# A change to a kernel

A Trainium2 kernel in raw Bass. Each change is traced through the code before it is run; then its result is given, and at the end why.

## The inputs

From the reference program:

~~~python
D_MODEL = 1024
BATCH = 1
SEQ = 256
DEPTH = 2
N_MIXERS = 4
ALPHA = (2 * DEPTH) ** 0.25
BETA = (8 * DEPTH) ** -0.25
LN_EPS = 1e-5
ML_HEADS = 4
ML_DV = D_MODEL // ML_HEADS
ML_DK = ML_DV // 2
ML_CHUNK = 64
ML_IN = 2 * ML_HEADS * ML_DK + 2 * D_MODEL + 4 * ML_HEADS
GLA_HEADS = 4
GLA_DK = D_MODEL // 2 // GLA_HEADS
GLA_DV = D_MODEL // GLA_HEADS
GLA_RANK = 16
GLA_TAU = 16.0
GLA_CHUNK = 32
GLA_IN = 2 * GLA_HEADS * GLA_DK + 2 * D_MODEL + 2 * GLA_RANK
LRU_WIDTH = D_MODEL
LRU_BLOCKS = 4
LRU_BW = LRU_WIDTH // LRU_BLOCKS
CONV_WIDTH = 4
LRU_C = 8.0
LRU_IN = 2 * LRU_WIDTH
MLA_HEADS = 8
MLA_NOPE = 128
MLA_ROPE = 64
MLA_DV = 128
MLA_Q_RANK = 384
MLA_KV_RANK = 256
MLA_IN = MLA_Q_RANK + MLA_KV_RANK + MLA_ROPE
ROPE_THETA = 10000.0
Q_BLOCK = 128
N_EXPERTS = 16
EXPERT_FF = 1024
CAPACITY_FACTOR = 2
N_MLSTM = (DEPTH - 0 + N_MIXERS - 1) // N_MIXERS
N_GLA = (DEPTH - 1 + N_MIXERS - 1) // N_MIXERS
N_LRU = (DEPTH - 2 + N_MIXERS - 1) // N_MIXERS
HEAD_DIM = 64
def setup_inputs(seed=0):
    out = dict(first_inputs(seed))
    for name, value in second_inputs(seed + 1).items():
        if name != "x":
            out[name + "_2"] = value
    for name, value in third_inputs(seed + 2).items():
        if name != "x":
            out[name + "_3"] = value
    return out
def setup_inputs(seed=0):
    import zlib
    import numpy as np
    out = dict(_drawn_inputs(seed))
    spreads = {}
    factors = {'mlstm_norm_g': 3.41,
     'gla_norm_g': 3.893,
     'l0_norm_g_2': 4.005,
     'l0_nsa_gate_b_2': 5.298,
     'l0_cmp_pe_k_2': 8.0,
     'mem_norm_g_2': 8.0,
     'pool_scale_3': 2.822,
     'c_w_in_3': 5.794,
     'c_w_out_3': 5.714,
     'rel_bias_3': 8.0,
     'final_norm_3': 2.789}
    for name, (base, spread) in spreads.items():
        noise = np.random.default_rng([zlib.crc32(name.encode()), seed]).standard_normal(out[name].shape)
        drawn = base * np.exp(spread * noise) if base else spread * noise
        out[name] = jnp.asarray(drawn.astype(out[name].dtype))
    for name, factor in factors.items():
        out[name] = (out[name] * factor).astype(out[name].dtype)
    return out
~~~

## The kernel

This version passes the check below. Parts that the changes do not touch are left out, as marked.

~~~python
import math
from contextlib import ExitStack, contextmanager
import numpy as np
import concourse.bass as bass
from concourse import mybir
F32 = mybir.dt.float32
F32R = mybir.dt.float32r
I32 = mybir.dt.int32
ALU = mybir.AluOpType
ACT = mybir.ActivationFunctionType
AX = mybir.AxisListType.X
P = 128
T = 256
TT = T // P
D = 1024
DC = D // P
BANK = 512
SLOT = 2048
PIECE = SLOT // 2
SLOTS = 12
# ... lines 21 to 34 left out
E, CAP, FF = 16, 2 * T // 16, 1024
QUADS = E * CAP // P
EQ = P // CAP
# ... lines 38 to 41 left out
FFC = D_FF // P
# ... lines 43 to 95 left out
class Machine:
    def __init__(self, nc, ctx, consts):
# ... lines 98 to 102 left out
        plan = [("weight_ring", SLOTS * SLOT), ("arena", ARENA), ("work", WORK), ("xT", 2 * DC * T), ("x", TT * D),
# ... lines 104 to 110 left out
        self.ring = self.place("weight_ring", [P, SLOTS, SLOT])
        self.ring_r = self.place("weight_lows", [P, RING, SLOT], F32R, self.at["weight_ring"])
        self.highs_r = self.place("weight_highs", [P, HIGHS, PIECE], F32R, self.at["weight_ring"] + 4 * RING * SLOT)
        self.arena = self.place("arena", [P, ARENA])
        self.arena_r = self.place("arena_halves", [P, ARENA], F32R, self.at["arena"])
        self.work = self.place("work", [P, WORK])
        self.work_r = self.place("work_halves", [P, WORK], F32R, self.at["work"])
        self.xT = self.place("xT", [P, DC, T])
        self.xT_r = self.place("xT_halves", [P, DC, 2, T], F32R, self.at["xT"])
        self.x_permuted = self.place("x_permuted", [P, TT, DC, P], F32, self.at["xT"] + 4 * DC * T)
        self.x = self.place("x", [P, TT, D])
        self.cst = self.place("constants", [P, cols])
        self.small = self.place("small", [P, 768])
        self.small_i = self.place("small_integers", [P, 2], I32)
        self.keep = self.work[:, 4608:5120]
        self.ps = ctx.enter_context(nc.psum_tensor("accumulators", [P, 8, BANK], F32))
# ... lines 127 to 136 left out
        self.slot_loaded = [ctx.enter_context(nc.semaphore(f"slot{i}_loaded")) for i in range(SLOTS)]
        self.used = ctx.enter_context(nc.semaphore("weights_used"))
# ... lines 139 to 153 left out
        self.router = self.small[:, 228:228 + DC * CAP].rearrange("p (c e) -> p c e", c=DC)
# ... lines 155 to 163 left out
    def place(self, name, shape, dt=F32, offset=None):
        return self.nc.alloc_sbuf_tensor_at(name, shape, dt, offset=self.at[name] if offset is None else offset)
# ... lines 166 to 169 left out
    def add_unit(self, stream, u, parts, sizes):
        slots = range(RING) if sizes else range(SLOTS)
        slot = min(slots, key=lambda i: (self.free_at[i], i))
        after = self.free_at[slot]
        self.loads[slot] += 16 * len(parts)
# ... lines 175 to 185 left out
        if not sizes:
            self.use_count += 1
            if slot >= RING:
                for q in (2 * (slot - RING), 2 * (slot - RING) + 1):
                    after = max(after, self.high_free[q])
                    self.high_free[q] = self.use_count
        self.free_at[slot] = self.use_count
        self.units.append((stream, u, after, None))
        return slot, self.loads[slot], self.use_count, pieces
    def add_pair(self, stream, u):
# ... lines 196 to 198 left out
        slot = 2 * min(range(SLOTS // 2), key=lambda i: (max(free(2 * i), free(2 * i + 1)), i))
        after = [free(k) for k in (slot, slot + 1)]
        if after[0] < after[1] and u < SPLITS:
            self.units += [(stream, u, after[k], k) for k in range(2)]
            self.loads[slot] += 32
        else:
            self.units.append((stream, u, max(after), None))
            self.loads[slot] += 16
        first, end = stream.ends(u)
        self.use_count = max(self.use_count, end)
        for k, at in ((slot, first), (slot + 1, end)):
# ... lines 210 to 213 left out
        return slot, self.loads[slot], end, []
    def add_extra(self, stream, u):
        k = self.extras % len(self.extra_loaded)
        self.extras += 1
        self.use_count = stream.ends(u)[1]
        return k, 16 * len(EXTRA_HOMES[k]) * ((self.extras - 1) // len(self.extra_loaded) + 1), self.use_count, []
    def extra_homes(self, k):
        flat = {"arena": self.arena, "xT": self.xT.rearrange("p c n -> p (c n)")}
        return [(flat[name][:, at:at + n * D], n) for name, at, n in EXTRA_HOMES[k]]
    def load_units(self, sp, used):
        while self.issued < len(self.units) and self.units[self.issued][2] <= used:
            stream, u, after, part = self.units[self.issued]
            if after > 0:
                sp.wait_ge(self.used, after)
# ... lines 228 to 234 left out
    def highs(self, act, end):
        while self.highs_made < min(end, len(self.pieces)):
# ... lines 237 to 239 left out
            if p.after > 0:
                act.wait_ge(self.used, p.after)
# ... lines 242 to 296 left out
        entries, before = self.entries, self.stages - 1
# ... lines 298 to 329 left out
class Piece:
    def __init__(self, n, stream, unit, start, size, buffer, after):
        self.n, self.stream, self.unit, self.start, self.size, self.buffer, self.after = n, stream, unit, start, size, buffer, after
    def raw(self):
        return self.stream.slot(self.unit)[:, self.start:self.start + self.size]
# ... lines 335 to 340 left out
class Stream:
    def __init__(self, m, units, sizes=(), pairs=0, extra=()):
# ... lines 343 to 345 left out
        for u, parts in enumerate(units):
            if u in extra:
                slot, full, end, pieces = m.add_extra(self, u)
            elif u < pairs:
                slot, full, end, pieces = m.add_pair(self, u)
            else:
                slot, full, end, pieces = m.add_unit(self, u, parts, sizes[u] if sizes else ())
            self.slots.append(slot)
# ... lines 354 to 357 left out
    def slot(self, u):
        if u < self.pairs:
            return self.m.ring[:, self.slots[u]:self.slots[u] + 2, :].rearrange("p k n -> p (k n)")
        return self.m.ring[:, self.slots[u], :]
    def ends(self, u):
# ... lines 363 to 365 left out
    def load(self, sp, u, part=None):
# ... lines 367 to 370 left out
        for place, src in self.parts[u]:
            sp.dma_start(place(self.slot(u)), src).then_inc(self.m.slot_loaded[self.slots[u]], 16)
    def part(self, u, c):
        if u in self.extra:
            for home, n in self.m.extra_homes(self.slots[u]):
                if c < n:
                    return home[:, c * D:(c + 1) * D]
                c -= n
        return self.slot(u)[:, c * D:(c + 1) * D]
    def load_extra(self, sp, u):
        (_, src), = self.parts[u]
        c = 0
        for home, n in self.m.extra_homes(self.slots[u]):
            sp.dma_start(home, src[:, c * D:(c + n) * D]).then_inc(self.m.extra_loaded[self.slots[u]], 16)
# ... lines 385 to 387 left out
    def wait_loaded(self, eng, u):
        if u in self.extra:
            eng.wait_ge(self.m.extra_loaded[self.slots[u]], self.full[u])
        else:
            eng.wait_ge(self.m.slot_loaded[self.slots[u]], self.full[u])
    def wait_used(self, eng, u):
        eng.wait_ge(self.m.used, self.end[u])
# ... lines 395 to 400 left out
class ColumnStream(Stream):
    def __init__(self, m, w, columns):
        units, sizes, self.first, self.per, self.step, self.widths = [], [], [], [], [], []
        wv = w.rearrange("(c p) n -> p c n", p=P)
        for pieces in columns:
# ... lines 406 to 414 left out
            for c in range(0, DC, per):
                at, parts = 0, []
                for col, n in pieces:
                    parts.append((lambda slot, at=at, n=n, per=per, width=width: slot[:, 0:per * width].rearrange("p (c n) -> p c n", c=per)[:, :, at:at + n],
# ... lines 419 to 432 left out
    def end_chunk(self, ins, u, c):
        if c % self.step[u] == self.step[u] - 1:
            ins.then_inc(self.m.used, 1)
    def wait_done(self, eng, u):
        self.wait_used(eng, self.first[u] + DC // self.per[u] - 1)
def rows_stream(m, w, rows):
    wv = w.rearrange("(c p) n -> p c n", p=P)
    units = [[(lambda slot: slot.rearrange("p (c n) -> p c n", c=2), wv[:, c:c + 2, :])] for c in range(0, rows // P, 2)]
    return Stream(m, units, [(PIECE, PIECE)] * len(units))
def expert_stream(m, wg, wu, wd):
# ... lines 443 to 449 stand in the diff
    return stream
def ffn_stream(m, wg, wu):
    ws = [w.rearrange("(c p) n -> p c n", p=P) for w in (wg, wu)]
    units = [[(lambda slot: slot.rearrange("p (c n) -> p c n", c=DC), w[:, :, u * T:(u + 1) * T])] for u in range(D_FF // T) for w in ws]
    return Stream(m, units, [(PIECE, PIECE)] * len(units))
# ... lines 455 to 457 left out
        last = pe.matmul(out, left[a], right[b], start=(start and i == 0), stop=(stop and i == 2), **kw)
# ... lines 459 to 471 left out
class RmsTail:
    def __init__(self, m, scratch, gain=None, final=None, rows=None, out=None, eps=1e-6):
        self.m, self.gain, self.final, self.rows, self.out, self.eps = m, gain, final, rows, out, eps
        self.diagonal = [scratch[:, t * P:(t + 1) * P] for t in range(TT)]
        self.sums = m.small[:, 0:8].rearrange("p (r t h) -> p r t h", r=2, t=TT)
# ... lines 477 to 481 left out
    def half(self, t, h):
        return self.m.x[:, t, h * BANK:(h + 1) * BANK]
# ... lines 484 to 513 left out
    def scalar(self, act, s):
        gain = self.m.columns[self.gain] if self.gain is not None else None
        def square(t, h):
            act.wait_ge(s["residual"], 2 * t + h + 1)
            act.activation(self.spare(t, h), self.half(t, h), ACT.Square, scale=D ** -0.5, accum_out=self.sums[:, 0, t, h:h + 1]).then_inc(s["squares"], 1)
        def square_again(t):
            act.wait_ge(s["normed"], t + 1)
            for h in range(2):
                act.activation(self.spare(t, h), self.half(t, h), ACT.Square, scale=D ** -0.5, accum_out=self.sums[:, 1, t, h:h + 1]).then_inc(s["again"], 1)
# ... lines 523 to 551 left out
    def vector(self, dve, s, acc, add, last):
# ... lines 553 to 557 left out
        def factor(r, t):
# ... lines 559 to 563 left out
            dve.tensor_scalar(f, self.sums[:, r, t, 0:1], self.sums[:, r, t, 1:2], self.eps, ALU.add, ALU.add).then_inc(s["mean_ready"], 1)
# ... lines 565 to 604 left out
class LateTail(RmsTail):
# ... lines 606 to 639 left out
    def scalar(self, act, s):
# ... lines 641 to 644 left out
        def square(r, t, h, done, counted):
            act.wait_ge(done, 2 * t + h + 1)
            act.activation(self.junk(t, h), self.half(t, h), ACT.Square, scale=D ** -0.5, accum_out=self.sums[:, r, t, h:h + 1]).then_inc(counted, 1)
# ... lines 648 to 673 left out
    def vector(self, dve, s, acc, add, last):
# ... lines 675 to 681 left out
        def normed(t):
            dve.wait_ge(s["squares"], 2 * t + 2)
            f = self.rstd[:, 0, t:t + 1]
            dve.tensor_scalar(f, self.sums[:, 0, t, 0:1], self.sums[:, 0, t, 1:2], self.eps, ALU.add, ALU.add).then_inc(s["mean_ready"], 1)
# ... lines 686 to 688 left out
            for h in range(2):
                x = self.half(t, h)
                dve.scalar_tensor_tensor(x, x, f, self.rows[:, h * BANK:(h + 1) * BANK], ALU.mult, ALU.mult).then_inc(s["normed"], 1)
# ... lines 692 to 700 left out
        sums = self.sums[:, 0 if self.final is None else 1]
        dve.wait_ge(s["squares"] if self.final is None else s["again"], 2 * TT)
        dve.scalar_tensor_tensor(self.factor, sums[:, :, 0], self.eps, sums[:, :, 1], ALU.add, ALU.add).then_inc(s["mean_ready"], 1)
# ... lines 704 to 718 left out
class LnTail:
    def __init__(self, m, layer, i, norm, into, scratch=None, eps=1e-5):
        self.m, self.norm, self.into, self.scratch, self.eps = m, norm, into, scratch, eps
        self.rows = m.norm_rows[i]
        self.g, self.b = (m.columns[f"{k}_{layer}{i}"] for k in ("ln_g", "ln_b"))
        self.stats = m.small[:, 0:24].rearrange("p (t h k) -> p t h k", t=TT, h=2)
# ... lines 725 to 728 left out
        if into == "router":
            flat = m.x_permuted.rearrange("p t c n -> p (t c n)")
            self.names = ("answered", "residual", "stats", "aggregates", "var_ready", "std_ready", "factors", "shift_ready", "turned", "vector_moved",
# ... lines 732 to 741 left out
    names = ("answered", "residual", "stats", "aggregates", "var_ready", "std_ready", "factors", "shift_ready", "vector_normed",
             "scalar_normed", "turned", "vector_moved", "scalar_moved", "logits", "shifted", "warmed", "parts", "parts_moved")
    rms_names = ("squared", "squares_summed", "mean_of_squares", "root_of_mean", "factored")
    def half(self, t, h):
        return self.m.x[:, t, h * BANK:(h + 1) * BANK]
    def place(self, t, h):
        return self.m.ps[:, 2 * t + h, :]
# ... lines 749 to 757 left out
    def route(self, pe, s):
# ... lines 759 to 768 left out
        for r in range(2):
# ... lines 770 to 773 left out
            for j in range(4):
                c = 4 * r + j
                last = pe.matmul(m.ps[j * CAP:(j + 1) * CAP, 0, 0:T], m.router[:, c, :], m.xT[:, c, :],
                                 start=(r == 0), stop=(r == 1), tile_position=(0, j * CAP))
# ... lines 778 to 805 left out
    def scalar(self, act, s):
# ... lines 807 to 810 left out
        def normed(t, h):
            act.wait_ge(s["shift_ready"], t + 1)
            act.activation(self.half(t, h), self.place(t, h), ACT.Identity, scale=self.rstd[:, t:t + 1],
# ... lines 814 to 854 left out
    def centre(self, dve, s):
        link, sums = self.link, self.m.ps[:, 4, 0:2 * E]
        dve.wait_ge(s["router_summed"], 1)
        link(dve.tensor_copy(self.offset, sums[:, E:2 * E]))
        dve.scalar_tensor_tensor(self.weights, bview(sums[:, 0:E], 1, DC), -1.0 / D, self.weights, ALU.mult, ALU.add).then_inc(s["router_centred"], 1)
# ... lines 860 to 872 left out
    def normed(self, dve, s, residual=None):
        m = self.m
        aggregates = chain(dve, s["aggregates"])
        factors = chain(dve, s["factors"])
        def piece(t, h):
            residual(t, h).then_inc(s["residual"], 1)
        def stat(t, h):
            if self.into == "router":
# ... lines 881 to 887 stand in the diff
            dve.wait_ge(s["stats"], 2 * t + 2)
            aggregates(dve.bn_aggr(self.mv[:, t, :], self.stats[:, t, :, :]))
            dve.tensor_scalar(self.rstd[:, t:t + 1], self.mv[:, t, 1:2], self.eps, None, ALU.add).then_inc(s["var_ready"], 1)
        def factor(t):
            dve.wait_ge(s["std_ready"], t + 1)
            factors(dve.reciprocal(self.rstd[:, t:t + 1], self.rstd[:, t:t + 1]))
            dve.scalar_tensor_tensor(self.shift[:, t:t + 1], self.mv[:, t, 0:1], -1.0, self.rstd[:, t:t + 1], ALU.mult,
                                     ALU.mult).then_inc(s["shift_ready"], 1)
        if self.into == "router":
            piece(0, 0)
            stat(0, 0)
            piece(0, 1)
            stat(0, 1)
            aggregate(0)
            piece(1, 0)
            piece(1, 1)
            stat(1, 0)
            for k in (2, 3):
                dve.wait_ge(s["turned"], k + 1)
                dve.tensor_copy(m.xT[:, 2 * k:2 * k + 2, :], self.bank_of(k)).then_inc(s["vector_moved"], 1)
            stat(1, 1)
            aggregate(1)
            factor(0)
            factor(1)
            dve.wait_ge(s["shift_ready"], TT)
            dve.wait_ge(s["logits"], 1)
            for t in range(TT):
                dve.scalar_tensor_tensor(self.logits[:, t, :], m.ps[:, 4, t * E:(t + 1) * E], self.rstd[:, t:t + 1], self.offset, ALU.mult,
                                         ALU.add).then_inc(s["combined"], 1)
# ... lines 917 to 927 stand in the diff
                          ALU.mult).then_inc(s["vector_normed"], 1)
        def rest(c):
            return dve.tensor_tensor(m.xT_r[:, c, 1, :], self.scratch[:, c, :], m.xT_r[:, c, 0, :].bitcast(F32), ALU.subtract)
        if self.into in ("mixer", "rms"):
            m.xT_made = lambda pe, c: pe.wait_ge(s["vector_moved"], c + 1)
        if self.into == "mixer":
# ... lines 934 to 941 left out
        if self.into == "rms":
# ... lines 943 to 947 left out
            dve.tensor_scalar(self.spread, m.ps[:, 0, 0:T], 1.0 / D, 1e-6, ALU.mult, ALU.add).then_inc(s["mean_of_squares"], 1)
# ... lines 949 to 958 left out
class Out:
    def __init__(self, m, stream, chunks, lhs, tail, bank=0, hidden=None):
        self.m, self.stream, self.chunks, self.lhs, self.tail, self.bank, self.hidden = m, stream, chunks, lhs, tail, bank, hidden
        tail.bank = (bank + 4) % 8
    def place(self, t, h):
        return self.m.ps[:, self.bank + 2 * t + h, :]
# ... lines 965 to 968 left out
    def product(self, pe, i, t, h, last=False):
        p = self.stream.pieces[i // 2][i % 2]
        right = [x[:, h * BANK:(h + 1) * BANK] for x in (p.high(), p.low())]
        return three(pe, self.place(t, h), self.lhs(i, t), right, i == 0, last)
    def chunk(self, pe, i, order=(0, 1), before=None):
# ... lines 974 to 979 left out
        last.then_inc(self.m.used, 1)
    def finish(self, pe, answered, ready=None):
# ... lines 982 to 990 left out
        for h in range(2):
            last = self.product(pe, a, 1, h)
            if h == 1:
                last.then_inc(m.used, 1)
            self.product(pe, b, 1, h, True).then_inc(m.used if h == 1 else answered, 1)
# ... lines 996 to 1003 left out
    def vector(self, dve, s, add=1.0):
        self.m.lows(dve, self.stream.last_piece() + 1 + AHEAD)
        self.tail.vector(dve, s, self.place, add, lambda eng: self.stream.wait_used(eng, self.stream.n - 1))
class JoinedOut:
    def __init__(self, m, stream, chunks, lhs, tail):
        self.m, self.stream, self.chunks, self.tail = m, stream, chunks, tail
# ... lines 1010 to 1027 left out
    def vector(self, dve, s):
        self.m.lows(dve, self.stream.last_piece() + 1)
        self.tail.vector(dve, self.own(s), self.out.place, 1.0, lambda eng: self.stream.wait_used(eng, self.stream.n - 1))
# ... lines 1031 to 1049 left out
def head_normed(dve, link, eps_added, std_ready, o, out, stats, mv, rstd, eps):
    for t in range(TT):
        link(dve.bn_stats(stats[:, 6 * t:6 * t + 6], o(t)))
    for t in range(TT):
        link(dve.bn_aggr(mv[:, 2 * t:2 * t + 2], stats[:, 6 * t:6 * t + 6]))
# ... lines 1055 to 1063 left out
def mlstm(m, in_stream, out_stream, tail):
# ... lines 1065 to 1076 left out
    rows = w[0:H, 4096:4096 + 4 * T].rearrange("p (d k t) -> p d k t", d=2, k=2)
# ... lines 1078 to 1080 left out
    stats, mv, rstd = ([m.small[:, 64 + 18 * h + a:64 + 18 * h + a + n] for h in range(H)] for a, n in ((0, 12), (12, 4), (16, 2)))
# ... lines 1082 to 1106 left out
    with m.stage("mlstm", *proj.names, *joined.names, "exp_in", "exp_out", "gates_ready", "rows_turned", "m_ready", "em_ready", "back_turned",
# ... lines 1108 to 1123 left out
        def _(pe):
# ... lines 1125 to 1157 left out
            def sums(h, d):
# ... lines 1159 to 1186 left out
            def between(u, k):
# ... lines 1188 to 1194 left out
                if at in SUMS:
                    sums(SUMS.index(at) // 2, SUMS.index(at) % 2)
# ... lines 1197 to 1283 left out
        def _(dve):
# ... lines 1285 to 1316 left out
            def moments(h):
                acc = h_acc[h]
                for t in range(TT):
                    link(dve.bn_stats(stats[h][:, 6 * t:6 * t + 6], acc[:, t, :]))
                for t in range(TT):
                    link(dve.bn_aggr(mv[h][:, 2 * t:2 * t + 2], stats[h][:, 6 * t:6 * t + 6]))
# ... lines 1323 to 1403 left out
def moe(m, stream, layer, routed, tail, after_rows, under=None):
    ar = m.arena
    xin = ar[:, 0:4096].rearrange("p (q c n) -> p q c n", q=QUADS, c=DC)
    scatter = ar[:, 8192:9216].rearrange("p (q t) -> p q t", q=QUADS)
# ... lines 1408 to 1410 left out
    sg = ar[:, 12288:12288 + D]
    out = ar[:, 4096:4096 + D]
# ... lines 1413 to 1419 left out
    hT = w[:, 2304:2304 + D].rearrange("p (c n) -> p c n", c=DC)
# ... lines 1421 to 1428 left out
    gate, up, down, turn = (bank_pair(k) for k in (0, 2, 4, 6))
    sums = (2, 6)
    STEP = EQ * DC // 4
    HALF = DC // 2
    REST = (QUADS - 1) * P
    def gathered_at(c):
        return m.ps[:, (6, 7, 4, 5)[c // 2], c % 2 * P:c % 2 * P + P]
    def rest_at(c):
        return m.ps[:, 4 + c % HALF, 0:REST].rearrange("p (q n) -> p q n", n=P)
    norms = m.norms
    tail.then = stream_after(m, stream)
    with m.stage("moe", "max_ready", "exp_ready", "steps", "aff_ready", "aff_turned", "pos_ready", "pos_turned", "sel_ready", "selg_ready",
                 "gathered", "xin_vector", "xin_scalar", "scatter_turned", "scatter_moved", "gate_done", "hidden_ready", "hidden_turned",
                 "hT_ready", "scalar_half", "vector_half", "summed", "added", "row_steps", *(n for n in tail.names[2:15] if n not in (("logits",) if tail.into == "mixer" else ("logits", "shifted"))), *(tail.rms_names if tail.into == "rms" else ()), "warmed", "permuted", "normed", *(under.names if under else ()), joined=True) as (block, s):
        @block.sync
        def _(sp):
# ... lines 1445 to 1447 left out
            for q in range(QUADS):
# ... lines 1449 to 1469 left out
        def _(pe):
            def gather(c, place, at):
                for t in range(TT):
                    last = pe.matmul(place, m.x_permuted[:, t, c, :], sel[:, t].rearrange("p e j -> p (e j)")[:, at], start=(t == 0), stop=(t == TT - 1))
                return last
            def gather_first():
                pe.wait_ge(s["sel_ready"], 1)
                pe.wait_ge(s["permuted"], TT)
                for c in range(HALF):
# ... lines 1479 to 1481 left out
            def gather_second():
                for c in range(HALF, DC):
# ... lines 1484 to 1486 left out
            def gather_rest(i):
                if i == 0:
                    pe.wait_ge(s["sel_ready"], 2)
                    pe.wait_ge(s["xin_vector"], HALF)
                    pe.wait_ge(s["xin_scalar"], HALF)
                if i == 2:
                    pe.wait_ge(s["xin_vector"], HALF + 2)
                if i == 3:
                    pe.wait_ge(s["xin_scalar"], HALF + 2)
                for c in (2 * i, 2 * i + 1):
                    last = gather(c, m.ps[:, 4 + c % HALF, 0:REST], slice(P, P + REST))
                last.then_inc(s["gathered"], 1)
            def scatter_turn():
                pe.wait_ge(s["selg_ready"], TT)
                for q in range(QUADS):
# ... lines 1502 to 1504 left out
                last.then_inc(s["scatter_turned"], 1)
            def summed(q):
                if q == 0:
                    pe.wait_ge(s["scatter_moved"], 2)
                pe.wait_ge(s["scalar_half"], q + 1)
# ... lines 1510 to 1518 stand in the diff
                for t in range(TT):
                    for half in range(2):
# ... lines 1521 to 1538 stand in the diff
            last.then_inc(s["aff_turned"], 1)
            m.busy(pe, 2, 13)
            pe.wait_ge(s["pos_ready"], 1)
            for t in range(TT):
                last = pe.transpose(m.ps[:, 0, t * E:(t + 1) * E], took[:, t * P:(t + 1) * P], ident[0:E, 0:E])
            last.then_inc(s["pos_turned"], 1)
            m.busy(pe, 2, 2)
            gather_first()
            for q in range(QUADS):
                for j in range(0, 3 * DC, 2):
                    if q == 0:
                        if j == 0:
                            pe.wait_ge(s["xin_vector"], HALF // 2)
                        if j == 4:
                            pe.wait_ge(s["xin_vector"], HALF)
                        if j in (8, 10, 12, 14):
                            gather_rest((j - 8) // 2)
                        if j == 2 * DC:
                            pe.wait_ge(s["xin_vector"], 2 * HALF)
                            pe.wait_ge(s["xin_scalar"], 2 * HALF)
                        if j == 20:
                            scatter_turn()
                    if j == 2 and q > 0:
                        summed(q - 1)
                    if j == DC and q > 0:
                        pe.wait_ge(s["added"], 4 * q)
                    if under:
                        under.tensor(pe, s, q, j)
                    if j == 2 * DC:
                        pe.wait_ge(s["hidden_ready"], q + 1)
                        for c in range(DC):
                            last = pe.transpose(turn[:, c * P:(c + 1) * P], hid[:, c:D:DC], ident)
                        last.then_inc(s["hidden_turned"], 1)
                        pe.wait_ge(s["hT_ready"], q + 1)
# ... lines 1573 to 1579 stand in the diff
                    if q == 0 and j < DC:
                        if j % 4:
                            continue
                        duo = range(EQ)
                    for e in duo:
                        stream.wait_loaded(pe, first + e)
                    acc = (gate, up, down)[j // DC]
                    for c in range(4):
                        at = j % DC // 4 * 4 + c
                        if (q, c) == (0, 2) and j < DC:
                            pe.wait_ge(s["xin_scalar"], HALF // 2 if j == 0 else HALF)
                        for half in range(2):
                            for e in duo:
                                tokens = xin[:, q, at, e * CAP:(e + 1) * CAP] if j < 2 * DC else hT[:, at, e * CAP:(e + 1) * CAP]
                                last = pe.matmul(acc[e * CAP:(e + 1) * CAP, half * BANK:(half + 1) * BANK], tokens,
                                                 stream.part(first + e, c)[:, half * BANK:(half + 1) * BANK],
                                                 start=(at == 0), stop=(at == DC - 1), tile_position=(0, e * CAP))
                                if half == 1 and (c == 3 or (c == 1 and first + e < SPLIT)):
# ... lines 1598 to 1605 stand in the diff
            def xin_first():
                for c in (2, 3, 6, 7):
                    act.wait_ge(s["gathered"], c // 2 + 1)
                    act.activation(xin[:, 0, c, :], gathered_at(c), ACT.Identity, scale=g[:, c:c + 1], bias=b[:, c:c + 1]).then_inc(s["xin_scalar"], 1)
            def xin_rest(r):
                act.wait_ge(s["gathered"], 6 + 2 * r)
                for i in range(2, HALF):
                    c = HALF * r + i
# ... lines 1614 to 1623 left out
            for q in range(QUADS):
                stream.wait_used(act, STEP * (3 * q + 1) - 1)
                act.activation(sg, gate, ACT.Silu).then_inc(s["gate_done"], 1)
                if q == 0:
                    xin_rest(0)
                    xin_rest(1)
                if under:
                    under.scalar(act, s, q)
                if q == 0:
                    act.wait_ge(s["scatter_turned"], 1)
# ... lines 1634 to 1640 stand in the diff
            tail.scalar(act, s)
            m.highs(act, stream_after(m, stream).piece(2))
        @block.vector
        def _(dve):
            link = chain(dve, s["steps"])
            def xin_first(cs):
# ... lines 1647 to 1649 left out
            def xin_rest(r):
                dve.wait_ge(s["gathered"], 5 + 2 * r)
                for i in range(2):
                    c = HALF * r + i
                    dve.tensor_scalar(xin[:, 1:, c, :], rest_at(c), g[:, c:c + 1], b[:, c:c + 1], ALU.mult, ALU.add).then_inc(s["xin_vector"], 1)
            def chosen(t, e0, e1):
                link(dve.tensor_tensor(sel[:, t, e0:e1], bview(slot_no, 1, e1 - e0), bview(pos[:, t, e0:e1], 2, CAP), ALU.is_equal))
            def answer(q, t, h):
                dve.wait_ge(s["summed"], 4 * q + 2 * t + h + 1)
                x, y = tail.half(t, h), m.ps[:, sums[t] + h, :]
# ... lines 1660 to 1669 left out
            for k in range(CAP // 8):
# ... lines 1671 to 1678 left out
            for t in range(TT):
                chosen(t, 0, EQ)
            dve.sem_inc(s["sel_ready"], 1)
            xin_first((0, 1))
            for t in range(TT):
                chosen(t, EQ, E)
            dve.sem_inc(s["sel_ready"], 1)
            for t in range(TT):
                dve.tensor_tensor(selg[:, t], sel[:, t], bview(aff[:, t, :], 2, CAP), ALU.mult).then_inc(s["selg_ready"], 1)
# ... lines 1688 to 1690 left out
            for q in range(QUADS):
                if q == 1:
                    dve.wait_ge(s["row_steps"], 2 * TT)
                if q > 0:
                    for t in range(TT):
                        for h in range(2):
                            answer(q - 1, t, h).then_inc(s["added"], 1)
                if under and q == 1:
                    under.angles(dve, s)
                if under and q == QUADS - 1:
                    under.lines(dve, s)
                stream.wait_used(dve, STEP * (3 * q + 2) - 1)
# ... lines 1703 to 1705 left out
                dve.tensor_copy(hT.rearrange("p c n -> p (c n)"), turn).then_inc(s["hT_ready"], 1)
                if under and q == 0:
                    under.normed(dve, s)
                if q == 0:
                    dve.wait_ge(s["scatter_turned"], 1)
                    dve.tensor_copy(scatter[:, 0:2].rearrange("p q t -> p (q t)"), m.ps[:, 6, :]).then_inc(s["scatter_moved"], 1)
                if under and q == 0:
                    under.moved(dve, s)
                stream.wait_used(dve, STEP * (3 * q + 3) - 1 if q < QUADS - 1 else stream.n - 1)
                dve.tensor_copy(out[:, BANK:2 * BANK], down[:, BANK:2 * BANK]).then_inc(s["vector_half"], 1)
# ... lines 1716 to 1723 left out
def gla(m, in_stream, out_stream, tail):
    LOW, Q, K, V, Z = 0, 1, 2, 3, 5
    H, DK, DV, R = 4, P, 2 * P, GLA_RANK
# ... lines 1727 to 1739 left out
    stats, mv, rstd = ([m.small[:, 64 + 18 * h + a:64 + 18 * h + a + n] for h in range(H)] for a, n in ((0, 12), (12, 4), (16, 2)))
# ... lines 1741 to 1766 left out
    tail.early = True
    with m.stage("gla", *proj.names, *joined.names, "gate_w_scaled", "bias_ready", "gates_made", "sizes", "negatives", "exp_out", "ln_out", "steps", "sums_ready",
# ... lines 1769 to 1935 left out
        def _(dve):
# ... lines 1937 to 1945 left out
            def sums(h):
# ... lines 1947 to 1976 left out
            def moments(h):
                dve.wait_ge(s["kept"], h + 1)
                for t in range(TT):
                    link(dve.bn_stats(stats[h][:, 6 * t:6 * t + 6], h_acc[h][:, t, :]))
# ... lines 1981 to 2043 left out
class MemoryUnder:
# ... lines 2045 to 2049 left out
        self.m, self.a, self.rows, self.tiles = m, a, rows, tiles
# ... lines 2051 to 2066 left out
    def begin(self, sp, s, used):
        sp.wait_ge(self.m.used, used)
# ... lines 2069 to 2094 left out
    def tensor(self, pe, s, q, j):
        m, memT = self.m, self.m.xT
        if (q, j) == (QUADS - 1, 10):
            pe.wait_ge(s["bias_loaded"], 32)
            pe.wait_ge(s["gate_done"], QUADS)
# ... lines 2100 to 2129 left out
    def scalar(self, act, s, q):
        m = self.m
        if q == 0:
            act.wait_ge(s["memory_loaded"], 16)
            for t in range(TT):
                act.activation(m.work[:, 0:D], self.mem[:, t, :], ACT.Square, accum_out=self.ss[:, t:t + 1]).then_inc(s["squares"], 1)
# ... lines 2136 to 2145 left out
        if q == 3:
            act.wait_ge(s["hidden_turned"], QUADS)
# ... lines 2148 to 2151 left out
    def normed(self, dve, s):
        dve.wait_ge(s["squares"], TT)
        dve.tensor_scalar(self.ss, self.ss, 1.0 / D, 1e-6, ALU.mult, ALU.add).then_inc(s["mean_ready"], 1)
# ... lines 2155 to 2190 left out
    def __init__(self, m, stream, kinds, places, cos=None, sin=None, tmp=None, half=(), late=None):
        self.m, self.stream, self.kinds, self.places, self.late = m, stream, kinds, places, late
        self.cos, self.sin, self.tmp, self.half = cos, sin, tmp, half
# ... lines 2194 to 2208 left out
        m, stream = self.m, self.stream
# ... lines 2210 to 2279 left out
        rows = slice(0, HD) if (u, h) in self.half else slice(None)
# ... lines 2281 to 2327 left out
    def __init__(self, q, k, v, rows, gate, high, low, causal=True, out=((6, 384), (7, 384)), own=None, compressed=None):
        self.q, self.k, self.v, self.rows, self.gate, self.high, self.low = q, k, v, rows, gate, high, low
# ... lines 2330 to 2338 left out
class Heads:
# ... lines 2340 to 2346 left out
        self.sums = [m.small[:, 24 * p + 6:24 * p + 12] for p in range(2)]
# ... lines 2348 to 2392 left out
    def exponentials(self, act, s, i):
        u, p = self.units[i], i % 2
        least, sums = self.least[p], self.sums[p]
        limited = self.limited[i]
        if u.compressed:
            limited += 1
            act.wait_ge(s["limits"], limited)
            for t in range(TT):
                x = self.cs[p][:, t, :]
                act.activation(x, x, ACT.Exp, bias=least[:, t:t + 1], scale=-1.0, accum_out=sums[:, t:t + 1]).then_inc(s["exp_out"], 1)
        if not u.causal:
            act.wait_ge(s["limits"], limited + 1)
        for b in range(2):
            for t in range(TT):
                j = 2 + 2 * b + t
                x = self.L[p][:, b, u.span(t)]
                if u.causal:
                    limited += 1
                    act.wait_ge(s["limits"], limited)
                    act.activation(x, x, ACT.Exp, bias=least[:, j:j + 1], scale=-1.0, accum_out=sums[:, j:j + 1]).then_inc(s["exp_out"], 1)
                else:
                    act.activation(x, self.m.ps[:, 4 + b, u.span(t)], ACT.Exp, bias=least[:, j:j + 1], scale=self.scale,
                                   accum_out=sums[:, j:j + 1]).then_inc(s["exp_out"], 1)
    def weigh(self, dve, s, i, link):
        u, p = self.units[i], i % 2
        sums = self.sums[p]
        dve.wait_ge(s["exp_out"], self.exps[i + 1])
        first = 0 if u.compressed else 2
# ... lines 2421 to 2424 left out
        for b in range(2):
            for t in range(TT):
                x = self.L[p][:, b, u.span(t)]
                j = 2 + 2 * b + t
                dve.tensor_scalar(x, x, sums[:, j:j + 1], None, ALU.mult).then_inc(s["weights"], 1)
        if u.compressed:
            dve.tensor_tensor(self.cs[p], self.cs[p], bview(sums[:, 0:2], 2, NCMP), ALU.mult).then_inc(s["weights"], 1)
# ... lines 2432 to 2455 left out
    def answer(self, pe, s, i):
# ... lines 2457 to 2471 left out
        last.then_inc(s["summed"], 1)
    def sums_out(self, u):
        rows = self.out_rows(u)
# ... lines 2475 to 2480 left out
    def gate(self, dve, s, i):
        u = self.units[i]
        dve.wait_ge(s["summed"], i + 1)
# ... lines 2484 to 2487 left out
        rows = self.out_rows(u)
# ... lines 2489 to 2492 left out
        rows = self.out_rows(u)
# ... lines 2494 to 2501 left out
        rows = slice(k * HD, (k + 1) * HD)
# ... lines 2503 to 2534 left out
        g, i, rows = h // 4, h % 4, slice(h % 2 * HD, h % 2 * HD + HD)
# ... lines 2536 to 2549 left out
    first = 4
    early = 2 * (n - first)
    chunks = [(u.high, u.low) for u in units[0:8:2] + units[8:]]
    tail = LateTail(m, w[:, 3712:3968], "l1_norm_g", rows_of=w[:, 3456:3712])
# ... lines 2554 to 2765 left out
def odd_layer(m, in_stream, out_stream, a, kvm, cos, sin):
    H = RET_HEADS
# ... lines 2768 to 2782 left out
    stats = m.small[:, 48:72].rearrange("p (t k) -> p t k", t=TT)
# ... lines 2784 to 2793 left out
    tail = LateTail(m, w[:, 0:256], "ffn1_norm_0", a["final_norm_g_2"], w[:, 5120:6144])
# ... lines 2795 to 2981 left out
def ffn(m, gu_stream, down_stream, tail):
    hT = m.arena_r[:, 0:2 * FFC * T].rearrange("p (k c t) -> p k c t", k=2, c=FFC)
# ... lines 2984 to 2997 left out
    with m.stage("ffn", "silu_out", "gate_copied", "gate_summed", "up_copied", "up_summed", "hidden", "hidden_high", "hidden_low", "scaled", "spread", "spread_moved", *tail.names, joined=True) as (block, s):
# ... lines 2999 to 3005 left out
        def _(pe):
            for u in range(n):
                for part in range(2):
# ... lines 3009 to 3016 left out
                    for c in range(DC):
# ... lines 3018 to 3028 left out
                        if c % 4 == 3:
                            last.then_inc(m.used, 1)
# ... lines 3031 to 3088 left out
def pool_conv(m, in_stream, out_stream, a, tail):
    C, B, S, J = 4, 4, 4, 8
    GATE, VALUE, POOLED = 0, 1, 2
    PAD = CONV_K - 1
    OFF = 16
# ... lines 3094 to 3114 left out
    stats, mv, rstd = m.small[:, 80:92], m.small[:, 92:96], m.small[:, 96:98]
    ident = m.const("ident")
    first = m.const("pool_count").rearrange("p (g t) -> p g t", g=C)
# ... lines 3118 to 3127 left out
    with m.stage("pool_conv", *proj.names, *("out_" + n for n in tail.names), "spread", "spread_moved", "pool_w_loaded", "conv_w_loaded", "cw_copied", "cw_spread",
# ... lines 3129 to 3138 left out
        def _(sp):
            sp.wait_ge(m.used, in_stream.begin)
# ... lines 3141 to 3250 left out
        def _(dve):
# ... lines 3252 to 3275 left out
            for g in range(C):
                sums = lv[g + 1][:, 0, OFF:]
# ... lines 3278 to 3299 left out
            added = [s["eps_added"], 0]
# ... lines 3301 to 3310 left out
class SelectedHeads(Heads):
# ... lines 3312 to 3338 left out
    def high(self, act, s, i):
        u = self.units[i]
        act.wait_ge(s["summed"], i + 1)
# ... lines 3342 to 3348 left out
def selected_attention(m, in_stream, out_stream, tiles, tail):
# ... lines 3350 to 3375 left out
    first = 5
    out = Out(m, out_stream, len(units), lambda c, t: [x[:, t * P:(t + 1) * P] for x in (units[c].high, units[c].low)], tail)
    early = 4
    with m.stage("selected", *proj.names, *heads.names, *("out_" + n for n in tail.names), "index_scores", "relu_out", "index_steps", "index_used", "index_spread", "keys_moved", "weights_moved", joined=True) as (block, s):
# ... lines 3380 to 3386 left out
        def _(pool):
            pool.wait_ge(m.bias_stored, 32)
            pool.wait_ge(m.used, in_stream.begin)
# ... lines 3390 to 3580 left out
        tail = LateTail(m, scratch, f"ffn2_norm_{layer}")
# ... lines 3582 to 3628 left out
def begin(m, x, gate_b):
# ... lines 3630 to 3632 left out
    def place(k, t, c):
        return m.xT_r[:, c:c + 2, k, t * P:(t + 1) * P]
    with m.stage("begin", "first_rows", "last_rows", "ident_loaded", "turned", "high_moved", "low_moved", "router_zeroed") as (block, s):
        @block.sync
        def _(sp):
            sp.dma_start(m.x[:, 0, :], x[0, 0:P, :]).then_inc(s["first_rows"], 16)
            sp.dma_start(ident, m.consts[:, 0:P]).then_inc(s["ident_loaded"], 16)
            sp.dma_start(m.x[:, 1, :], x[0, P:T, :]).then_inc(s["last_rows"], 16)
# ... lines 3641 to 3648 left out
        def _(pe):
            pe.wait_ge(s["ident_loaded"], 16)
            for t in range(TT):
                if t == 0:
                    pe.wait_ge(s["first_rows"], 16)
                else:
                    pe.wait_ge(s["last_rows"], 16)
# ... lines 3656 to 3660 left out
        def _(act):
            for t in range(TT):
                for c in range(0, DC, 2):
                    act.wait_ge(s["turned"], (DC * t + c) // 2 + 1)
                    act.copy(place(0, t, c), pair(t, c)).then_inc(s["high_moved"], 1)
            m.highs(act, 1)
        @block.vector
        def _(dve):
            for t in range(TT):
                for c in range(0, DC, 2):
                    dve.wait_ge(s["high_moved"], (DC * t + c) // 2 + 1)
                    dve.tensor_tensor(place(1, t, c), pair(t, c), place(0, t, c).bitcast(F32), ALU.subtract).then_inc(s["low_moved"], 1)
# ... lines 3673 to 3678 left out
        tail = LnTail(m, layer, 0, norms[0] + (a["moe_router"][layer],), "router")
# ... lines 3680 to 3683 left out
        after = LnTail(m, layer, 1, norms[1], "mixer" if layer == 0 else "rms",
                       (m.work[:, 0:2048] if layer == 0 else m.arena[:, 2048:4096]).rearrange("p (c n) -> p c n", c=DC))
# ... lines 3686 to 3712 left out
    rows = nc.dram_tensor("bias_rows", (HEADS, 2 * T), F32, kind="Internal").ap()
# ... lines 3714 to 3717 left out
~~~

## The check

Each version is built for the chip and then run in the instruction-level simulator with its race detector on. The run must end, and the outputs must be finite and agree with the reference within bounds. A version can fail by a data race, a semaphore race, a deadlock, NaN or inf, wrong values, a read of memory that it has not written, or a refusal by the build. The simulator fills memory that was never written with NaN and refuses most reads of bytes that still belong to an earlier tile. The race detector takes semaphore waits and drains, with what follows from them, as order. Queue order serves between TensorE's matmuls and transposes, except in the row-tile case below; on another engine it does not order a compute instruction's write after an earlier compute instruction's read, whatever the distance. It also counts as data races, when nothing orders them, two engines on one PSUM bank and 32-partition quadrant, reads included; two matmuls from different row tiles of one tiling mode into one bank and quadrant; and two Pool instructions in which different Q7 cores both read or both write the same 16 partitions, the cores being counted from each operand's start partition. A wait on an engine's compute instruction covers its earlier compute instructions. Most reads of SBUF or PSUM bytes last written under another tensor's name are refused, padding included.

## Change 1, to the kernel above

~~~diff
--- before.py
+++ after.py
@@ -443,7 +443,8 @@
     ws = [w.rearrange("(q e) (p a c) n -> q a e p (c n)", e=EQ, p=P, c=4) for w in (wg, wu, wd)]
     units = [[(lambda slot: slot, w[q, a, e])] for q in range(QUADS) for w in ws for a in range(DC // 4) for e in range(EQ)][:-EQ]
     rows = wd.rearrange("(q e) (p c) n -> q c e p n", e=EQ, p=P)[QUADS - 1]
-    ends = [[(lambda slot, k=k: slot[:, k * D:(k + 1) * D], rows[c, e + k]) for k in range(2)] for c in range(DC // 2, DC) for e in range(0, EQ, 2)]
+    ends = [[(lambda slot, e=e: slot[:, e * BANK:(e + 1) * BANK], rows[c, e][:, half * BANK:(half + 1) * BANK]) for e in range(EQ)]
+            for half in range(2) for c in range(DC // 2, DC)]
     stream = Stream(m, units + ends, (), len(units), EXTRA)
     start = next(i for i, x in enumerate(m.units) if x[0] is stream)
     m.units[start:] = sorted(m.units[start:], key=lambda x: x[2])
@@ -881,7 +882,7 @@
                 dve.wait_ge(s["residual"], 2 * t + h + 1)
                 x = self.half(t, h)
             else:
-                dve.wait_ge(s["summed"], 4 * (QUADS - 1) + 2 * t + h + 1)
+                dve.wait_ge(s["summed"], 4 * (QUADS - 1) + 2 * h + t + 1)
                 x = self.place(t, h)
             dve.bn_stats(self.stats[:, t, h, :], x).then_inc(s["stats"], 1)
         def aggregate(t):
@@ -917,11 +918,11 @@
             dve.wait_ge(s["combined"], TT)
             return
         stat(0, 0)
+        stat(1, 0)
         stat(0, 1)
         aggregate(0)
-        stat(1, 0)
+        stat(1, 1)
         factor(0)
-        stat(1, 1)
         aggregate(1)
         factor(1)
         dve.tensor_scalar(self.half(1, 0), self.place(1, 0), self.mv[:, 1, 0:1], self.rstd[:, 1:2], ALU.subtract,
@@ -1510,9 +1511,8 @@
                 pe.wait_ge(s["vector_half"], q + 1)
                 for t in range(TT):
                     for half in range(2):
-                        place = m.ps[:, sums[t] + half, :] if q < QUADS - 1 else tail.place(t, half)
-                        pe.matmul(place, scatter[:, q, t * P:(t + 1) * P],
-                                  out[:, half * BANK:(half + 1) * BANK], start=q < QUADS - 1, stop=True).then_inc(s["summed"], 1)
+                        pe.matmul(m.ps[:, sums[t] + half, :], scatter[:, q, t * P:(t + 1) * P],
+                                  out[:, half * BANK:(half + 1) * BANK], start=True, stop=True).then_inc(s["summed"], 1)
             def residual():
                 if under:
                     pe.wait_ge(s["bias_lines"], 1)
@@ -1521,18 +1521,25 @@
                         pe.matmul(tail.place(t, half), ident, tail.half(t, half), start=True, stop=False)
             pe.sem_inc(m.entered, 1)
             m.busy(pe, 2, 3)
-            def last_rows(j):
-                for c in (j, j + 1):
-                    first = stream.n - DC + 2 * (c - DC // 2)
-                    for e in range(0, EQ, 2):
-                        stream.wait_loaded(pe, first + e // 2)
-                    for half in range(2):
-                        for e in range(EQ):
-                            last = pe.matmul(down[e * CAP:(e + 1) * CAP, half * BANK:(half + 1) * BANK], hT[:, c, e * CAP:(e + 1) * CAP],
-                                             stream.slot(first + e // 2)[:, e % 2 * D + half * BANK:e % 2 * D + (half + 1) * BANK],
-                                             start=False, stop=(c == DC - 1), tile_position=(0, e * CAP))
-                            if half == 1 and e % 2 == 1:
-                                last.then_inc(m.used, 1)
+            def last_columns(half):
+                for c in range(HALF, DC):
+                    u = stream.n - DC + HALF * half + c - HALF
+                    stream.wait_loaded(pe, u)
+                    for e in range(EQ):
+                        last = pe.matmul(down[e * CAP:(e + 1) * CAP, half * BANK:(half + 1) * BANK], hT[:, c, e * CAP:(e + 1) * CAP],
+                                         stream.slot(u)[:, e * BANK:(e + 1) * BANK], start=False, stop=(c == DC - 1), tile_position=(0, e * CAP))
+                    last.then_inc(m.used, 1)
+                    if (half, c) == (1, HALF):
+                        last_sum(0)
+            def last_sum(half):
+                if half == 0:
+                    pe.wait_ge(s["added"], 4 * QUADS - 4)
+                    pe.wait_ge(s["scalar_half"], QUADS)
+                else:
+                    pe.wait_ge(s["vector_half"], QUADS)
+                for t in range(TT):
+                    pe.matmul(tail.place(t, half), scatter[:, QUADS - 1, t * P:(t + 1) * P], out[:, half * BANK:(half + 1) * BANK],
+                              start=False, stop=True).then_inc(s["summed"], 1)
             pe.wait_ge(s["aff_ready"], 1)
             for t in range(TT):
                 last = pe.transpose(m.ps[0:E, 1, t * P:(t + 1) * P], aff[:, t, :], ident)
@@ -1573,7 +1580,7 @@
                     if (q, j) == (QUADS - 1, 3 * DC - 4):
                         residual()
                     if q == QUADS - 1 and j >= 3 * DC - 4:
-                        last_rows(j % DC)
+                        last_columns((j - 3 * DC + 4) // 2)
                         continue
                     first = EQ * (3 * DC * q + j // 4 * 4) // 4
                     duo = (0, 1) if j % 4 == 0 else (2, 3)
@@ -1598,8 +1605,7 @@
                                     last.then_inc(m.used, 1)
                         if (q, j, c) == (0, 0, 1):
                             gather_second()
-            pe.wait_ge(s["added"], 4 * QUADS - 4)
-            summed(QUADS - 1)
+            last_sum(1)
             tail.tensor(pe, s)
         @block.scalar
         def _(act):
@@ -1634,7 +1640,7 @@
                     act.copy(scatter[:, 2:4].rearrange("p q t -> p (q t)"), m.ps[:, 7, :]).then_inc(s["scatter_moved"], 1)
                 if q == QUADS - 1:
                     tail.warm_root(act, s)
-                stream.wait_used(act, STEP * (3 * q + 3) - 1 if q < QUADS - 1 else stream.n - 1)
+                stream.wait_used(act, STEP * (3 * q + 3) - 1 if q < QUADS - 1 else stream.n - 1 - HALF)
                 if q > 0:
                     act.wait_ge(s["summed"], 4 * q)
                 act.copy(out[:, 0:BANK], down[:, 0:BANK]).then_inc(s["scalar_half"], 1)
~~~

### Trace

**Step 1. The hunks.**
- `expert_stream`: the 8 `ends` units go from two full-width rows each (2 parts) to one (half, c) each with four 512-column parts.
- `stat`: the wait on `s["summed"]` becomes 12 + 2h + t + 1.
- `normed`, non-router path: the order becomes stat(0,0), stat(1,0), stat(0,1), aggregate(0), stat(1,1), factor(0), aggregate(1), factor(1).
- `summed(q)`: only the `sums` banks (2, 3, 6, 7) remain, with start=True.
- `last_rows` becomes `last_columns(half)`, and `last_sum(half)` is new. They touch banks 4 and 5, banks 0 to 3, `used`, `summed`, `scalar_half`, `vector_half` and `added`.
- The call becomes `last_columns((j - 3 * DC + 4) // 2)`.
- The tail of the PE block becomes `last_sum(1)`.
- ScalarE at q = 3 waits for unit n - 1 - HALF.

**Step 2. Stream shapes and counts.** E=16, CAP=32, QUADS=4, EQ=4, DC=8. `units` holds 4·3·2·4 - 4 = 92 entries and `ends` holds 8, so n = 100. Each end unit fills 4·512 = 2048 = SLOT columns. The place lambda binds `e=e`; `rows[c, e][:, half...]` is evaluated when the list is built, so no late binding arises. `add_unit` adds 16·4 = 64 to `loads`, and `load` issues four DMAs of 16 each. `wait_loaded` therefore waits for all four parts.

**Step 3. Do the unit index and `used` agree?** j = 20 gives half 0 and j = 22 gives half 1. u = 92 + 4·half + c - 4 runs 92..95, then 96..99, in list order. Each unit gets one `last.then_inc(m.used, 1)`, 8 in total; `add_unit` counts one per unit. The increment sits on the e = 3 matmul, and matmuls complete in order, so it covers e = 0..2 as well. The numbers match.

**Step 4. Accumulation in `down`.** At j = 16 and 18, c = 0..3 open both banks 4 and 5 with start=(at == 0). `last_columns(0)` adds c = 4..7 to bank 4, and `last_columns(1)` does the same to bank 5, with start=False. The Trainium skill's PSUM page says that first_mm clears bits over one bank and the written quadrants only. The experts sit in distinct quadrants, so each sum stays whole. Width 512 is one bank, and the `hT` and slot slices have 128 partitions.

**Step 5. Can ScalarE read bank 4 while TensorE writes it?** ScalarE waits for unit 99 - 4 = 95, the last writer of bank 4. From then TensorE writes bank 5, then banks 0 and 2. The copy reads `down[:, 0:BANK]`, bank 4 alone. Its write to `out[:, 0:BANK]` follows `act.wait_ge(s["summed"], 12)`, after the q = 2 readers. Different banks, and the old readers have finished.

**Step 6. Could `last_sum(0)` deadlock?** It sits after unit 96 and waits for added ≥ 12 and scalar_half ≥ 4. VectorE makes added 12 at the top of q = 3, and TensorE already waited for it at j = 8. ScalarE needs unit 95 and summed 12, both issued earlier. `under.tensor(pe, s, 3, 22)` also comes before it in the j = 22 trip. The printed lines of `under.scalar` at q = 3 wait for hidden_turned 4, reached at j = 16; its remaining lines and `warm_root` are left out. No cycle appears in the printed lines.

**Step 7. The final sums.** `residual()` opens banks 0..3 with start=True before j = 20's columns. It overwrites gate and up after `hidden_ready` 4. `last_sum(0)` adds to bank 0 (t=0) and bank 2 (t=1), and `last_sum(1)` to banks 1 and 3. VectorE copies bank 5 after unit 99 and raises vector_half to 4, which `last_sum(1)` waits for. Both halves of `out` are therefore read after being written.

**Step 8. `summed` against `stat`.** The values are (t0,h0)=13, (t1,h0)=14, (t0,h1)=15, (t1,h1)=16. The new expression 12 + 2h + t + 1 gives 13, 14, 15, 16 for the same pairs. While VectorE reads bank 0 or 2, TensorE writes only 1 and 3, so no bank conflict follows.

**Step 9. The reordered statistics.** `stat` ends in `dve.bn_stats(self.stats[:, t, h, :], x).then_inc(s["stats"], 1)`. On the non-router path:
- stat(0,0): stats becomes 1.
- stat(1,0): becomes 2.
- stat(0,1): becomes 3 when it completes.
- `aggregate(0)`: `dve.wait_ge(s["stats"], 2 * t + 2)` waits for 2.

The question is whether 2 covers everything the following `bn_aggr(self.mv[:, 0, :], self.stats[:, 0, :, :])` reads. It reads (0,0) and (0,1). The value 2 is met by (0,0) and (1,0), while (0,1) may still be in flight. In the old order the second increment was (0,1), which made the constant right.

**Step 10. Does anything else close it?** The wait inside stat(0,1) on summed 15 comes before its own bn_stats and says nothing of that write landing. `aggregates(...)` receives the bn_aggr already issued, so its chaining comes too late. No other VectorE instruction or drain stands between. The Trainium skill's VectorE page states that the pipeline DRAIN does not make a same-engine read-after-write safe, and that such a read can come back stale. Six columns of `m.small` are read by bn_aggr unordered with their write.

**Step 11. The rest of that path.** aggregate(1) waits for 4, and stat(1,1) is the fourth increment, so t = 1 is covered. The router path keeps its order 00, 01, aggregate(0), 10, 11, aggregate(1), with 2 and 4 correct. The faulty path is the `after` tail, built with "mixer" or "rms"; the `summed` branch of `stat` serves it in the MoE stage.

**Step 12. Weighing.** Loading, the `used` counts, PSUM groups and the new cross-engine waits hold in the printed lines. The one fault is aggregate(0)'s threshold, one increment short after the reorder. It is unordered on every schedule, so the race detector should report a VectorE write and read of `stats[:, 0, 1, :]`. No deadlock or build refusal is foreseen ahead of it. The forecast is a data race.

Verdict before the run: it fails with a data race (chance of passing: 4 in 100).

### Result

The version failed with a data race.

~~~text
RaceCondition: Single-core race (core 0)
READ(small_61) without proper synchronization with prior op WRITE(small_61) which is DVE instruction #238, but this READ is only synchronized with DVE instructions through #237.
Prior Instruction I-3020 : DVE BNStats wait:S[set0_20]>=15 out=[dt.float32@small_61_set+6:[[768, 128], [1, 6]]] in=[dt.float32@accumulators_set+512:[[4096, 128], [1, 512]]]  update:S[set0_23]++1
Current Instruction I-3022 : DVE BNStatsAggregate wait:S[set0_23]>=2 out=[dt.float32@small_61_set+24:[[768, 128], [1, 2]]] in=[dt.float32@small_61_set:[[768, 128], [1, 12]]]  update:S[set0_24]++1
~~~

## Trying a fix

Step 9 found it. I-3020, waiting for `summed` >= 15, is stat(0, 1), DVE instruction #238, writing `small` from column 6. I-3022 is `bn_aggr` reading columns 0 to 11 after `stats` >= 2, ordered only through #237, stat(1, 0). On this path aggregate(0) needs 3.

~~~diff
--- before.py
+++ after.py
@@ -887,5 +887,5 @@
             dve.bn_stats(self.stats[:, t, h, :], x).then_inc(s["stats"], 1)
         def aggregate(t):
-            dve.wait_ge(s["stats"], 2 * t + 2)
+            dve.wait_ge(s["stats"], 2 * t + 2 if self.into == "router" else t + 3)
             aggregates(dve.bn_aggr(self.mv[:, t, :], self.stats[:, t, :, :]))
             dve.tensor_scalar(self.rstd[:, t:t + 1], self.mv[:, t, 1:2], self.eps, None, ALU.add).then_inc(s["var_ready"], 1)
~~~

Off the router path the waits become 3 and 4, exactly the increments of stat(0, 1) and stat(1, 1); all are issued before their wait, so no deadlock arises. The router path keeps 2 and 4. No increment is added, and the fourth follows the wait for 3. The remaining risk is a second fault behind the first, in left-out tail lines or in the split column sums, whose printed waits and PSUM groups hold. Chance of passing: 88 in 100.

The patched version passed the check.

The run confirms that waits for 3 and 4 off the router path pass the check; the patched version was not run on a chip. The patch cures the fault: aggregate(0) now waits for stat(0, 1), whose output it reads, and the router path keeps 2 and 4. It gives up no part of the change. Moving stat(0, 1) back ahead of stat(1, 0) would also mend it, at the cost of the new order of the statistics.

## Why change 1 failed

The deciding rule is in the Trainium skill's VectorE page: the DRAIN does not make a same-engine read-after-write safe, and stale reads were measured on trn2 without a semaphore. A chip can therefore be harmed too, giving wrong statistics; this particular pair is not run there.

Before the change stat(0,1) was the second increment of `s["stats"]`, and that order alone made the constant `2 * t + 2` sufficient for t = 0.

The trace in hindsight. The forecast was right. Steps 9 and 10 decided it, and they hold.

Step 8's detail "While VectorE reads bank 0 or 2, TensorE writes only 1 and 3" holds for the `stat` reads. After `summed` reaches 13, TensorE still writes bank 2 for t = 1, then units 97 to 99 into `down`, and only then banks 1 and 3, but VectorE waits for unit 99 before stat(0,0), so only the writes to banks 1 and 3 can meet its reads of bank 0 or 2. Its conclusion holds, because those banks differ from the one being read.

Step 6 left `warm_root` and part of `under.scalar` open. The patched version keeps the same cross-engine waits and finishes, so no deadlock arises there in the simulator. Steps 4 and 5 took banks 4 and 5 for `down` from `bank_pair`, whose definition is left out.

To carry over. When instructions that share one counting semaphore are reordered, recount for each later wait which increments meet its threshold, including waits on the same VectorE queue whose constants did not change.
